# A change to a kernel

A Trainium2 kernel in Tile. Each change is traced through the code before it is run; then its result is given, and at the end why.

## The inputs

From the reference program:

~~~python
D_MODEL = 2048
BATCH = 1
SEQ = 512
DEPTH = 1
ATTN_WIDTH = D_MODEL // 2
ATTN_HEAD_DIM = 128
ATTN_HEADS = ATTN_WIDTH // ATTN_HEAD_DIM
DILATED_BRANCHES = ((128, 1), (512, 4), (2048, 16))
ROPE_THETA = 500000.0
ROPE_DIM = ATTN_HEAD_DIM // 4
HG_WIDTH = D_MODEL - ATTN_WIDTH
HG_EXPAND = 128
HG_HEADS = HG_WIDTH // HG_EXPAND
HG_CHUNK = 64
MIX_WIDTH = ATTN_WIDTH + HG_WIDTH
IN_COLS = 3 * ATTN_WIDTH + 4 * HG_WIDTH
D_FF = 4 * D_MODEL
N_MOD = 6
EPS = 1e-6
kernel_name = 'hybrid_dilated_attn_hgrn2_block'
_drawn_inputs = setup_inputs
def setup_inputs(seed: int = 0) -> dict:
    key = jax.random.key(seed)
    ks = jax.random.split(key, 20)
    f32 = jnp.float32
    nrm = lambda k, shape, scale: jax.random.normal(k, shape, f32) * scale
    gain = lambda k, shape: 1.0 + 0.05 * jax.random.normal(k, shape, f32)
    x = jax.random.normal(ks[0], (BATCH, SEQ, D_MODEL), f32)
    c = jax.random.normal(ks[1], (BATCH, D_MODEL), f32)
    positions = (jnp.arange(SEQ, dtype=jnp.int32)[None, :]
                 + jax.random.randint(ks[2], (BATCH, 1), 0, 4096, dtype=jnp.int32))
    return {
        'x': x,
        'c': c,
        'positions': positions,
        'norm1_w': gain(ks[3], (DEPTH, D_MODEL)),
        'w_ada': nrm(ks[4], (DEPTH, D_MODEL, N_MOD * D_MODEL), 0.5 * D_MODEL ** -0.5),
        'b_ada': nrm(ks[5], (DEPTH, N_MOD * D_MODEL), 0.02),
        'w_in': nrm(ks[6], (DEPTH, D_MODEL, IN_COLS), D_MODEL ** -0.5),
        'q_norm_w': gain(ks[7], (DEPTH, ATTN_HEAD_DIM)),
        'k_norm_w': gain(ks[8], (DEPTH, ATTN_HEAD_DIM)),
        'attn_out_norm_w': gain(ks[9], (DEPTH, ATTN_WIDTH)),
        'hg_lb_logits': nrm(ks[10], (DEPTH + 1, HG_WIDTH), 0.5),
        'hg_norm_w': gain(ks[11], (DEPTH, HG_EXPAND)),
        'w_out': nrm(ks[12], (DEPTH, MIX_WIDTH, D_MODEL), MIX_WIDTH ** -0.5),
        'norm2_w': gain(ks[13], (DEPTH, D_MODEL)),
        'w_ff1': nrm(ks[14], (DEPTH, D_MODEL, D_FF), D_MODEL ** -0.5),
        'w_ff2': nrm(ks[15], (DEPTH, D_FF, D_MODEL), D_FF ** -0.5),
    }
def setup_inputs(seed=0):
    import zlib
    import numpy as np
    out = dict(_drawn_inputs(seed))
    spreads = {}
    factors = {'norm1_w': 4.863,
     'q_norm_w': 8.0,
     'k_norm_w': 8.0,
     'attn_out_norm_w': 31.162,
     'hg_lb_logits': 7.483,
     'hg_norm_w': 7.366,
     'norm2_w': 8.0}
    for name, (base, spread) in spreads.items():
        noise = np.random.default_rng([zlib.crc32(name.encode()), seed]).standard_normal(out[name].shape)
        drawn = base * np.exp(spread * noise) if base else spread * noise
        out[name] = __import__('jax').numpy.asarray(drawn.astype(out[name].dtype))
    for name, factor in factors.items():
        out[name] = (out[name] * factor).astype(out[name].dtype)
    return out
~~~

## The kernel

This version passes the check below. Parts that the changes do not touch are left out, as marked.

~~~python
from contextlib import ExitStack
import concourse.bass as bass
import concourse.tile as tile
from concourse import mybir
from concourse._compat import with_exitstack
from concourse.masks import make_identity
F32 = mybir.dt.float32
F32R = mybir.dt.float32r
I32 = mybir.dt.int32
AF = mybir.ActivationFunctionType
ALU = mybir.AluOpType
AX = mybir.AxisListType
P = 128
D = 2048
S = 512
NK = D // P
NT = S // P
AH = 8
HH = 8
DH = 128
FF = 4 * D
EPS = 1e-6
MAGIC = 12582912.0
# ... lines 24 to 27 left out
NLEV = 6
QS = float(DH) ** -0.5
def _split(nc, pool, src, n=512, eng=None):
    hi = pool.tile([P, 512], F32R, name="whi", tag="whi")[:, 0:n]
    lo = pool.tile([P, 512], F32R, name="wlo", tag="wlo")[:, 0:n]
    nc.scalar.copy(hi, src)
    (eng or nc.vector).tensor_tensor(lo, src, hi.bitcast(F32), op=ALU.subtract)
    return hi, lo
@with_exitstack
def hybrid_block(ctx, tc, x, c, positions, norm1_w, w_ada, b_ada, w_in, q_norm_w, k_norm_w,
# ... lines 38 to 48 left out
    const = ctx.enter_context(tc.tile_pool(name="const", bufs=1))
    pw = ctx.enter_context(ExitStack())
    wr = pw.enter_context(tc.tile_pool(name="wr", bufs=4))
    pa = ctx.enter_context(ExitStack())
    ca = pa.enter_context(tc.tile_pool(name="ca", bufs=1))
    dr = ctx.enter_context(tc.tile_pool(name="dr", bufs=1, space=bass.MemoryType.DRAM))
    ps = ctx.enter_context(tc.tile_pool(name="ps", bufs=4, space=bass.MemoryType.PSUM))
    def bank(name, tag="bg"):
        return ps.tile([P, 512], F32, name=name, tag=tag)
    ident = const.tile([P, P], F32, name="ident")
    make_identity(nc, ident)
    mhalf = const.tile([P, 32], F32, name="mhalf")
    pool.memset(mhalf, -0.5)
    crow = ca.tile([P, P], F32, name="crow", tag="rows")
# ... lines 63 to 67 left out
    n1c = const.tile([P, NK], F32, name="n1c")
    dve.tensor_copy(n1c, ps_c[:, NK:2 * NK])
    bcol = const.tile([P, 96], F32, name="bcol")
    dve.tensor_copy(bcol, ps_c[:, 2 * NK:P])
    sc = const.tile([P, NK], F32, name="sc")
    sig_ready = act.activation(sc, ps_c[:, 0:NK], AF.Sigmoid)
    sc_ready = dve.tensor_tensor(sc, ps_c[:, 0:NK], sc, op=ALU.mult)
    rows = ca.tile([P, P], F32, name="rows", tag="rows")
    pool.memset(rows, 0.0)
    posi = ca.tile([NT, P], I32, name="posi")
# ... lines 78 to 82 left out
    cols = const.tile([P, 48], F32, name="cols")
    n2c, aoc, hgc, posc = cols[:, 0:16], cols[:, 16:24], cols[:, 40:41], cols[:, 44:48]
    rw = ca.tile([P, 2, 32], F32, name="rw")
    wcol = ca.tile([P, 2], F32, name="wcol")
# ... lines 87 to 90 left out
    lnc_sb = ca.tile([P, 512], F32, name="lnc_sb")
    pool.dma_start(lnc_sb, lnc)
    hgm = ca.tile([P, NLEV, 32], F32, name="hgm")
    pool.dma_start(hgm, hgmask.rearrange("p (l t) -> p l t", t=32))
    ifq = ca.tile([P, 16], F32, name="ifq")
    pool.dma_start(ifq, inv_freq.broadcast_to([P, 16]))
    def gemv(view, vec, col0, n=512, early=False):
        accs = [(work("acc") if early else gv.tile([P, 512], F32, name="acc"))[:, 0:n] for _ in range(2)]
        nk = 512 // n
        for k0 in range(0, NK, nk):
            raw = spare.pop(0) if early and spare else slot("araw") if early else gv.tile([P, 512], F32, name="araw", bufs=4)
# ... lines 102 to 111 left out
    def run_all(g):
        for _ in g:
            pass
        return gemv.acc
    def to_cols(accs, dst):
        nb = accs[0].shape[1] // P
        parts = 1 if nb == 4 else 2
# ... lines 119 to 129 left out
    g1c = const.tile([P, NK], F32, name="g1c")
    s1c = const.tile([P, NK], F32, name="s1c")
    g2c = const.tile([P, NK], F32, name="g2c")
    s2c = const.tile([P, NK], F32, name="s2c")
    gcol = const.tile([P, NK], F32, name="gcol")
    def mod_cols(kind, b, dst, nw, n=512, early=False):
        for _ in gemv(ada_v, sc, kind * D + b * n, n, early):
            yield
        nb = n // P
        d = dst[:, b * nb:(b + 1) * nb]
        yield from to_cols(gemv.acc, d)
        dve.tensor_tensor(d, d, bcol[:, kind * NK + b * nb:kind * NK + (b + 1) * nb], op=ALU.add)
        if nw is not None:
            mod_cols.last = dve.scalar_tensor_tensor(d, d, 1.0, nw[:, b * nb:(b + 1) * nb], op0=ALU.add, op1=ALU.mult)
        yield
    def mod_rows(kind, dst):
        col = gcol
        for b in range(4):
            yield from mod_cols(kind, b, col, None)
        yield
        pr = bank("pr")
        pe.transpose(pr[0:NK, 0:P], col, ident)
        row = work("row")
        act.copy(row[0:NK, 0:P], pr[0:NK, 0:P])
        nc.sync.dma_start(dst.rearrange("o (r p) -> (o r) p", p=P), row[0:NK, 0:P])
        yield
    def load_w(view, k0, c0, n=512, eng=None, ahead=True, raws=None):
        with tc.high_priority() if ahead else ExitStack():
            raw = wr.tile([P, 2, n], F32, name="wraw", tag="raw", bufs=4)
            nc.sync.dma_start(raw, view[:, k0:k0 + 2, c0:c0 + n])
            if raws is not None:
                raws[:] = [raw[:, 0], raw[:, 1]]
            return [_split(nc, wr, raw[:, j], n, eng if j else None) for j in range(2)]
    def tok_mm(banks, hi, lo, whi, wlo, first, last):
        for ti in range(NT):
            ts = slice(ti * P, (ti + 1) * P)
            pe.matmul(banks[ti], lhsT=hi[:, ts], rhs=whi, start=first, stop=False)
            pe.matmul(banks[ti], lhsT=hi[:, ts], rhs=wlo, start=False, stop=False)
            pe.matmul(banks[ti], lhsT=lo[:, ts], rhs=whi, start=False, stop=last)
    def ch_mm(banks, hi, lo, whi, wlo, first, last):
        for j in range(len(banks)):
            js = slice(j * P, (j + 1) * P)
            pe.matmul(banks[j], lhsT=whi[:, js], rhs=hi, start=first, stop=False)
            pe.matmul(banks[j], lhsT=whi[:, js], rhs=lo, start=False, stop=False)
            pe.matmul(banks[j], lhsT=wlo[:, js], rhs=hi, start=False, stop=last)
    def rstd_of(dst, ss, n, inv_n):
        dve.tensor_scalar(dst, ss, inv_n, EPS, op0=ALU.mult, op1=ALU.add)
        pool.tensor_tensor(dst, dst, mhalf[:, 0:n], op=ALU.pow)
    io = pa.enter_context(tc.tile_pool(name="io", bufs=30))
    pk = ctx.enter_context(ExitStack())
    gv = pk.enter_context(tc.tile_pool(name="gv", bufs=2))
    wk = pk.enter_context(tc.tile_pool(name="wk", bufs=8))
    atp = pk.enter_context(tc.tile_pool(name="atp", bufs=1))
    sm = pk.enter_context(tc.tile_pool(name="sm", bufs=4))
    edge = ctx.enter_context(tc.tile_pool(name="edge", bufs=1, side="right"))
    edge.tile([P, 24], F32, name="edge_pad")
    ph = ctx.enter_context(ExitStack())
    hp = ph.enter_context(tc.tile_pool(name="hp", bufs=1, side="right"))
    def slot(name, dt=F32):
        return io.tile([P, 512], dt, name=name, tag="io")
    def work(name, dt=F32):
        return wk.tile([P, 512], dt, name=name, tag="wk")
    def pair(i):
        return [hp.tile([P, S], F32R, name=f"{c}{i}", tag=f"{c}{i}") for c in ("hi", "lo")]
    def split_to(hl, src):
        act.copy(hl[0], src)
        dve.tensor_tensor(hl[1], src, hl[0].bitcast(F32), op=ALU.subtract)
# ... lines 197 to 200 left out
    for _ in range(8):
        next(first_scale)
    xs = [[slot("xs") for _ in range(4)] for _ in range(NT)]
    ssx = sm.tile([P, NT, 4], F32, name="ssx", bufs=1)
    rx = sm.tile([P, NT], F32, name="rx", bufs=1)
    for q in range(4):
        for ti in range(NT):
            nc.sync.dma_start(xs[ti][q], x_t[:, ti, q * 512:(q + 1) * 512])
    for q in range(4):
        for ti in range(NT):
# ... lines 211 to 221 left out
    spare.extend(hp.tile([P, 512], F32, name="araw", tag=f"{c}{k}") for k in range(8, NK) for c in ("hi", "lo"))
    for _ in range(8):
        next(second_scale)
    xnT = []
    for q in range(4):
        for ti in range(NT):
# ... lines 228 to 231 left out
        for j in range(4):
# ... lines 233 to 237 left out
            xnT.append(t)
    def first_groups(c_f, c_q, before, after):
        bt = [bank("prj", tag="mm") for _ in range(4)]
        bc = [bank("prc") for _ in range(2)]
# ... lines 242 to 251 left out
    def scale_block(k0):
        if k0 == 0:
            run_all(second_scale)
        elif k0 < 14:
            run_all(mod_cols(1, k0 // 2 + 1, g1c, n1c, 256, True))
        for k in (k0, k0 + 1):
            scaled(k)
    def shift_start(k0):
        if k0 == 14:
            for _ in range(12):
                bg_step()
    shift_done, behind = set(), []
    def shift_gen(b):
        yield from mod_cols(0, b, s1c, None, 512, True)
        shift_done.add(b)
    def shift_block(k0):
        behind.extend((k0, k0 + 1))
        for _ in range(8):
            bg_step()
        while k0 == NK - 2 and len(shift_done) < 4:
            bg_step()
        for k in [k for k in behind if k // 4 in shift_done]:
            shifted(k)
            behind.remove(k)
    def scaled(k):
        for l, t in zip((hhi, hlo), pair(k)):
            l.append(t)
        act.activation(xnT[k], xnT[k], AF.Copy, scale=g1c[:, k:k + 1])
        act.copy(hhi[k], xnT[k])
        dve.tensor_tensor(hlo[k], xnT[k], hhi[k].bitcast(F32), op=ALU.subtract)
    def shifted(k):
        act.activation(hhi[k], xnT[k], AF.Identity, bias=s1c[:, k:k + 1])
        act.activation(xnT[k], xnT[k], AF.Identity, bias=s1c[:, k:k + 1])
        dve.tensor_tensor(hlo[k], xnT[k], hhi[k].bitcast(F32), op=ALU.subtract)
    bgw = []
    def bg_step():
        while bgw:
            try:
                return next(bgw[0])
            except StopIteration:
                bgw.pop(0)
    tasks = []
    def tick(n=1):
        for _ in range(n):
            while tasks:
                try:
                    next(tasks[0])
                    break
                except StopIteration:
                    tasks.pop(0)
    owed = [0.0]
    def project(c0, mm, rate=1.85, after=None):
        banks = [bank("prj", tag="mm") for _ in range(4)]
        for k0 in range(0, NK, 2):
# ... lines 306 to 319 left out
    def split_mix():
        if len(mixp) == NK or mix[korder[len(mixp)]] is None:
            return False
        mixp.append(pair(len(mixp)))
        split_to(mixp[-1], mix[korder[len(mixp) - 1]])
        return True
    def split_early(k):
        if k >= 8 and len(mixp) < k - 1:
            split_mix()
    def evac(banks, name):
        ts = []
        for ti in range(NT):
            t = slot(name)
            with tc.high_priority():
                act.copy(t, banks[ti])
            ts.append(t)
        return ts
    def qk_norm(ts, i, rs):
        for ti in range(NT):
            jk = wk.tile([P, 512], F32, name="jk", tag="ev", bufs=2)
# ... lines 340 to 344 left out
            r = sm.tile([P, 4, 4, 16], F32, name="rot", bufs=2)
# ... lines 346 to 355 left out
        if i == 1:
            for ti in range(NT):
                for h in range(4):
                    hs = slice(h * DH, (h + 1) * DH)
                    act.activation(ts[ti][:, hs], ts[ti][:, hs], AF.Copy, scale=rs[:, ti, h:h + 1])
                yield
    def qk(c0, name, i):
        ts = evac(project(c0, tok_mm), name)
        rs = sm.tile([P, NT, 4], F32, name=f"rs{i}", bufs=2)
        bgw.insert(0, qk_norm(ts, i, rs))
        return ts if i else (ts, rs)
    def attention(qr, ks, vs):
        qs, rsq = qr
        place = {3: (0, 0), 2: (1, 0), 0: (1, 384), 1: (2, 0)}
        def heads_t(h):
            tT = []
            for i, src in enumerate((qs, ks)):
                pt = bank("ptq")
                for ti in range(NT):
                    pe.transpose(pt[:, ti * P:(ti + 1) * P], src[ti][:, h * DH:(h + 1) * DH], ident)
                t = work("qT")
                act.activation(t, pt, AF.Copy, scale=wcol[:, i:i + 1])
                tT.append(t)
            return tT
        def scores(h, qT, kT):
            lsum = sm.tile([P, NT], F32, name="lsum")
            m = sm.tile([P, NT], F32, name="m")
            ps_s = [bank("pscore") for _ in range(3)]
            s_sb = [work("s_sb") for _ in range(3)]
            for ti in (3, 2, 0, 1):
                n = (ti + 1) * P
                b, o = place[ti]
                pe.matmul(ps_s[b][:, o:o + n], lhsT=qT[:, ti * P:(ti + 1) * P], rhs=kT[:, 0:n], start=True, stop=True)
            for ti in (3, 2, 0, 1):
                n = (ti + 1) * P
# ... lines 391 to 399 left out
        def weights_t(s_sb):
            p_sb = []
            for b, tis in enumerate(((3,), (2, 0), (1,))):
                pT = bank("pT")
                p_sb.append(work("p_sb"))
                for ti in tis:
                    o = place[ti][1]
                    for sj in range(ti + 1):
                        c = slice(o + sj * P, o + (sj + 1) * P)
                        pe.transpose(pT[:, c], s_sb[b][:, c], ident)
                n = 256 if b == 2 else 512
                act.copy(p_sb[b][:, 0:n], pT[:, 0:n])
            return p_sb
        def values(h, p_sb, lsum):
            hs = slice(h * DH, (h + 1) * DH)
            po = bank("po")
            for ti in range(NT):
                b, o = place[ti]
                for sj in range(ti + 1):
                    pe.matmul(po[:, ti * P:(ti + 1) * P], lhsT=p_sb[b][:, o + sj * P:o + (sj + 1) * P],
                              rhs=vs[sj][:, hs], start=sj == 0, stop=sj == ti)
            dve.reciprocal(lsum, lsum)
            for ti in range(NT):
                dve.tensor_scalar(qs[ti][:, hs], po[:, ti * P:(ti + 1) * P], lsum[:, ti:ti + 1], None, op0=ALU.mult)
# ... lines 424 to 438 left out
    def attention_out(aos):
        ssa = sm.tile([P, NT, 2], F32, name="ssa", bufs=1)
        ra = sm.tile([P, NT], F32, name="ra", bufs=1)
        for ti in range(NT):
            for u in range(2):
                jk = wk.tile([P, 512], F32, name="jk", tag="ev", bufs=2)
# ... lines 445 to 455 left out
    def to_mix(k, src, hs, wcol):
        pt = bank("ptm")
        for ti in range(NT):
            pe.transpose(pt[:, ti * P:(ti + 1) * P], src[ti][:, hs], ident)
        mix[k] = slot("mix")
        act.activation(mix[k], pt, AF.Identity, scale=wcol)
    at_bufs = []
    def forget(hd, src, f, bias=0.0):
        act.activation(f, src, AF.Sigmoid, bias=bias)
        dve.tensor_scalar(f, f, omlb[:, hd:hd + 1], lb[:, hd:hd + 1], op0=ALU.mult, op1=ALU.add)
    def hgrn_q(ht):
        qb = project(3072 + ht * 512, ch_mm)
        qs = []
        for h in range(4):
            q = slot("gq")
            with tc.high_priority():
                act.copy(q, qb[h])
            qs.append(q)
        for q in qs:
            sg = wk.tile([P, 512], F32, name="sg", tag="ev", bufs=2)
# ... lines 476 to 478 left out
        return qs
    def blocks32(dst, lhs, rhs):
        for b in range(16):
            r0 = (b % 4) * 32
            bs = slice(b * 32, b * 32 + 32)
            pe.matmul(dst[r0:r0 + 32, (b // 4) * 32:(b // 4) * 32 + 32], lhsT=lhs[:, bs], rhs=rhs[:, bs],
                      start=True, stop=True)
    def hgrn_head(h, f, q, vs, ss):
        hs = slice(h * DH, (h + 1) * DH)
        AT = at_bufs[h % 2]
        far_sb = atp.tile([P, 6, P], F32, name="far_sb")
# ... lines 490 to 492 left out
        near = sm.tile([P, 4, 32], F32, name="near", bufs=2)
        def level(L):
            with tc.high_priority(offset=400):
                return level_ops(L)
        def level_ops(L):
# ... lines 498 to 500 left out
            if L == 1:
                dve.tensor_copy(zv[:, :, 0], kv[:, :, 0])
            else:
                dve.tensor_tensor(zv[:, :, 0], kv[:, :, 0], sv[:, :, 0], op=ALU.mult)
            dve.tensor_tensor(zv[:, :, 1], qv[:, :, 1], pv[:, :, 1], op=ALU.mult)
            if L < 256:
                if L == 1:
                    pool.memset(Sx, 1.0)
                    dve.tensor_copy(sv[:, :, 0], pv[:, :, 1])
                else:
                    dve.tensor_tensor(sv[:, :, 0], sv[:, :, 0], pv[:, :, 1, L - 1:L].broadcast_to([P, n, L]), op=ALU.mult)
                dve.tensor_tensor(pv[:, :, 1], pv[:, :, 1], pv[:, :, 0, L - 1:L].broadcast_to([P, n, L]), op=ALU.mult)
            return z
        def masked(src, l0, nl):
            mt = work("mt")[:, 0:nl * P].rearrange("p (l b t) -> p l b t", l=nl, t=32)
            for l in range(nl):
                dve.tensor_tensor(mt[:, l], src[:, l], hgm[:, l0 + l:l0 + l + 1].broadcast_to([P, 4, 32]), op=ALU.mult)
            if nl == 4:
                dve.tensor_tensor(mt[:, 0:2], mt[:, 0:2], mt[:, 2:4], op=ALU.add)
            return mt
# ... lines 521 to 545 left out
        for b in range(8):
            r0 = (b % 2) * 64
            c0 = (b // 2) * 32
            pe.matmul(pC[r0:r0 + 32, c0:c0 + 32], lhsT=z[:, b * 64:b * 64 + 32], rhs=z[:, b * 64 + 32:b * 64 + 64],
                      start=True, stop=True)
        z = zn
        yield
        zn = level(128)
        for b in range(4):
            pe.matmul(pC[0:64, P + b * 64:P + 64 + b * 64], lhsT=z[:, b * P:b * P + 64],
                      rhs=z[:, b * P + 64:b * P + P], start=True, stop=True)
        p32 = pC.rearrange("p (b t) -> p b t", t=32)
        act.copy(AT[0:32, :, 32:64], p32[0:32, 0:4])
        act.copy(AT[64:96, :, 96:128], p32[64:96, 0:4])
        act.copy(AT[0:64, :, 64:128], pC.rearrange("p (b t) -> p b t", t=64)[0:64, 2:6])
        z = zn
        yield
        zn = level(256)
        pD = bank("pD")
        for u in range(2):
            pe.matmul(pD[:, u * P:(u + 1) * P], lhsT=z[:, u * 256:u * 256 + P], rhs=z[:, u * 256 + P:u * 256 + 2 * P],
                      start=True, stop=True)
        act.copy(far_sb[:, 0:2].rearrange("p b t -> p (b t)"), pD[:, 0:256])
        z = zn
        yield
        pE = bank("pE")
        for u in range(2):
            pe.matmul(pE[:, u * 256:(u + 1) * 256], lhsT=z[:, u * P:(u + 1) * P], rhs=z[:, 256:512], start=True, stop=True)
        act.copy(far_sb[:, 2:6].rearrange("p b t -> p (b t)"), pE)
        yield
        tile_of = {(i, i): AT[:, i] for i in range(4)}
        for i, at in enumerate(((0, 1), (2, 3), (0, 2), (0, 3), (1, 2), (1, 3))):
            tile_of[at] = far_sb[:, i]
        po = bank("pho")
        for ti in range(NT):
            for sj in range(ti + 1):
                pe.matmul(po[:, ti * P:(ti + 1) * P], lhsT=tile_of[(sj, ti)], rhs=vs[sj][:, hs],
                          start=sj == 0, stop=sj == ti)
        act.copy(f, po)
        for ti in range(NT):
            t = slice(ti * P, (ti + 1) * P)
            act.activation(q[:, t], f[:, t], AF.Square, accum_out=ss[:, h, ti:ti + 1])
        yield
    def hgrn(fs, qs, vs, rs):
        ss = sm.tile([P, 4, NT], F32, name="hss", bufs=2)
        for h in range(4):
            yield from hgrn_head(h, fs[h], qs[h], vs, ss)
        rstd_of(rs.rearrange("p t h -> p (t h)"), ss.rearrange("p t h -> p (t h)"), 16, 1.0 / DH)
    def hg_gate(ht):
        gb = project(6144 + ht * 512, tok_mm, after=split_early if ht else None)
        gs = []
        for ti in range(NT):
            g = slot("gg")
            with tc.high_priority():
                act.copy(g, gb[ti])
            gs.append(g)
        for g in gs:
            sg = wk.tile([P, 512], F32, name="sg", tag="ev", bufs=2)
# ... lines 604 to 607 left out
    def hg_out(ht, gs, os_, rs):
        for _ in range(3):
            yield
        for h in range(4):
            hs = slice(h * DH, (h + 1) * DH)
            for ti in range(NT):
                dve.scalar_tensor_tensor(gs[ti][:, hs], os_[h][:, ti * P:(ti + 1) * P], rs[:, h, ti:ti + 1],
                                         gs[ti][:, hs], op0=ALU.mult, op1=ALU.mult)
            yield
            to_mix(8 + ht * 4 + h, gs, hs, hgc)
    for b in range(4):
        bgw.append(shift_gen(b))
    later = []
    gate1 = dr.tile([1, D], F32, name="gate1")
    gate2 = dr.tile([1, D], F32, name="gate2")
    later.append(mod_rows(2, gate1))
    for b in range(4):
        later.append(mod_cols(4, b, g2c, n2c))
        later.append(mod_cols(3, b, s2c, None))
    for i in range(2):
        at = ca.tile([P, 4, P], F32, name=f"AT{i}")
        pool.memset(at, 0.0)
        at_bufs.append(at)
    def keep(banks, name, scale=1.0):
        ts = []
        for b in banks:
            t = slot(name)
            act.activation(t, b, AF.Copy, scale=scale)
            ts.append(t)
        return ts
    def shift_through(col0):
        yield from gemv(win_v, s1c, col0, early=col0 < 4096 + 512)
        col = sm.tile([P, 8], F32, name="scol", bufs=2)
        yield from to_cols(gemv.acc, col[:, 0:4])
        for h in range(4):
            if col0 == 3072:
                dve.tensor_scalar(col[:, 4 + h:5 + h], col[:, h:h + 1], QS, None, op0=ALU.mult)
                sg = wk.tile([P, 512], F32, name="sg", tag="ev", bufs=2)
                act.activation(sg, hq0[h], AF.Sigmoid, scale=1.0 / QS, bias=col[:, h:h + 1])
                dve.scalar_tensor_tensor(hq0[h], hq0[h], col[:, 4 + h:5 + h], sg, op0=ALU.add, op1=ALU.mult)
            else:
                f, hd = ((f0, h), (f1, 4 + h))[(col0 - 4096) // 512]
                forget(hd, f[h], f[h], col[:, h:h + 1])
# ... lines 651 to 655 left out
    with tc.issue_after(mod_cols.last.ins):
        posf = ca.tile([NT, P], F32, name="posf")
        dve.tensor_copy(posf, posi)
        ps_v = bank("ps_v")
        pe.transpose(ps_v[:, 0:P], rows, ident)
        pe.transpose(ps_v[:, P:P + NT], posf, ident[0:NT, 0:NT])
        dve.tensor_copy(cols[:, 0:41], ps_v[:, 0:41])
        dve.tensor_copy(posc, ps_v[:, P:P + NT])
        lbm = ca.tile([P, 8], F32, name="lbm")
        lbe = ca.tile([P, 16], F32, name="lbe")
        lb = ca.tile([P, 8], F32, name="lb")
        omlb = ca.tile([P, 8], F32, name="omlb")
# ... lines 668 to 676 left out
        rot_w = ca.tile([P, 2, 4, NT, 16], F32, name="rot_w")
# ... lines 678 to 680 left out
        for ti in range(NT):
# ... lines 682 to 684 left out
        for e in (20, 10, 0):
# ... lines 686 to 689 left out
            if e:
                dve.scalar_tensor_tensor(rem, k, -PI2 * u, rem, op0=ALU.mult, op1=ALU.add)
            turns.append((k, u))
        for part in (PI2_1, PI2_2, PI2_3):
            for k, u in turns:
# ... lines 695 to 715 left out
    hrs = [sm.tile([P, 4, NT], F32, name=f"hrs{i}", bufs=1) for i in range(2)]
# ... lines 717 to 719 left out
    bgw[:] = later
    tasks.append(hgrn(f0, hq0, hv0, hrs[0]))
    q0 = qk(0, "aq", 0)
    k0_ = qk(1024, "ak", 1)
    v0 = evac(project(2048, tok_mm), "av")
    tasks.append(attention(q0, k0_, v0))
    hq1 = hgrn_q(1)
    hv1 = evac(project(5120 + 512, tok_mm), "gi")
    tasks.append(hgrn(f1, hq1, hv1, hrs[1]))
    q1 = qk(512, "aq", 0)
    k1 = qk(1024 + 512, "ak", 1)
    v1 = evac(project(2048 + 512, tok_mm), "av")
    tasks.append(attention(q1, k1, v1))
    gs = hg_gate(0)
    tasks.append(hg_out(0, gs, f0, hrs[0]))
    tasks.append(attention_out((q0[0], q1[0])))
    gs = hg_gate(1)
    tasks.append(hg_out(1, gs, f1, hrs[1]))
    while bgw:
        bg_step()
    def project_out(q, rate, after):
        banks = [bank("prj", tag="bg" if q % 2 and i < 2 else "mm") for i in range(4)]
        for i0 in range(0, NK, 2):
            for j, (whi, wlo) in enumerate(load_w(wout_v, korder[i0], q * 512)):
                i = i0 + j
                while q == 0 and len(mixp) <= i:
                    if not split_mix():
                        tick()
                while q == 0 and split_mix():
                    pass
                tok_mm(banks, *mixp[i], whi, wlo, i == 0, i == NK - 1)
                tick()
                owed[0] += rate
                while owed[0] >= 1.0:
                    bg_step()
                    owed[0] -= 1.0
                after(i)
        return banks
    def nothing(i):
        pass
    banks = project_out(0, 0, nothing)
    while tasks:
        tick()
    pk.close()
    pa.close()
    up = pw.enter_context(tc.tile_pool(name="up", bufs=1))
    xr = pw.enter_context(tc.tile_pool(name="xr", bufs=4))
    up_ = ctx.enter_context(ExitStack())
    gp = up_.enter_context(tc.tile_pool(name="gp", bufs=1))
    x1p = up_.enter_context(tc.tile_pool(name="x1p", bufs=1))
    gv = up_.enter_context(tc.tile_pool(name="gv2", bufs=2))
    wk = gv
    gate1_bc = gp.tile([P, D], F32, name="gate1_bc", tag="gate")
    for q in range(4):
        qs_ = slice(q * 512, (q + 1) * 512)
        nc.sync.dma_start(gate1_bc[:, qs_], gate1[:, qs_].broadcast_to([P, 512]))
    bgw.append(mod_rows(5, gate2))
    x1 = [[x1p.tile([P, 512], F32, name=f"x1_{ti}_{q}") for q in range(4)] for ti in range(NT)]
    x1d = dr.tile([S, D], F32, name="x1d").rearrange("(t p) d -> p t d", p=P)
    ss2 = const.tile([P, NT, 4], F32, name="ss2")
    r2 = const.tile([P, NT], F32, name="r2")
    uT = [up.tile([P, S], F32, name=f"u{k}") for k in range(NK)]
    h2 = [None] * NK
    def x1_transposed(q, tag):
        yield
        yield
        for j in range(4):
            k = q * 4 + j
            pt = bank("pt2", tag=tag)
            for ti in range(NT):
                pe.transpose(pt[:, ti * P:(ti + 1) * P], x1[ti][q][:, j * P:(j + 1) * P], ident)
            act.activation(uT[k], pt, AF.Copy, scale=g2c[:, k:k + 1])
            yield
    def u_split(k):
        if k < 12:
            h2[k] = pair(k)
            split_to(h2[k], uT[k])
    def residual(q, banks):
        qs_ = slice(q * 512, (q + 1) * 512)
        with tc.high_priority():
            for ti in range(NT):
                dve.tensor_tensor(x1[ti][q], banks[ti], gate1_bc[:, qs_], op=ALU.mult)
        for ti in range(NT):
            t = x1[ti][q]
            dve.tensor_tensor(t, t, xin[ti], op=ALU.add)
            act.activation(xin[ti], t, AF.Square, accum_out=ss2[:, ti, q:q + 1])
            pool.dma_start(x1d[:, ti, qs_], t)
    for q in range(4):
        xin = []
        for ti in range(NT):
            t = xr.tile([P, 512], F32, name="xin", tag="x")
            act.dma_start(t, x_t[:, ti, q * 512:(q + 1) * 512])
            xin.append(t)
        if q:
            banks = project_out(q, 1.7, u_split if q == 3 else nothing)
        residual(q, banks)
        tasks.append(x1_transposed(q, "bg" if q < 3 else "mm"))
    while bgw:
        bg_step()
    dve.tensor_reduce(r2, ss2, axis=AX.X, op=ALU.add)
    rstd_of(r2, r2, NT, 1.0 / D)
    def first_hidden():
        banks = [bank("f1") for _ in range(4)]
        accs = [gv.tile([P, 512], F32, name="acc") for _ in range(2)]
        rbc = gv.tile([P, 512], F32, name="rbc", bufs=1)
        raws = []
        for k0 in range(0, NK, 2):
            for j, (whi, wlo) in enumerate(load_w(ff1_v, k0, 0, 512, None, raws=raws)):
# ... lines 828 to 832 left out
                if k < 2:
                    dve.tensor_scalar(accs[k], raws[j], s2c[:, k:k + 1], None, op0=ALU.mult)
                else:
                    dve.scalar_tensor_tensor(accs[k % 2], raws[j], s2c[:, k:k + 1], accs[k % 2], op0=ALU.mult, op1=ALU.add)
                if 2 <= k < 8:
                    tick()
                if k == 8:
                    pr = bank("prow", tag="mm")
                    for ti in range(NT):
                        pe.transpose(pr[:, ti * P:(ti + 1) * P], r2[:, ti:ti + 1].broadcast_to([P, P]), ident)
                    act.copy(rbc, pr)
                if k >= 8:
                    for i in range((k - 8) * 2, (k - 8) * 2 + 2):
                        if i <= k:
                            h2_finish(i, rbc)
        bias = sm2
        run_all(to_cols(accs, bias))
        for j in range(4):
            r = xr.tile([P, 512], F32, name="relu", tag="x")
            dve.tensor_tensor(r, banks[j], rbc, op=ALU.mult)
            act.activation(r, r, AF.Relu, bias=bias[:, j:j + 1])
            yield r
    def h2_finish(k, rbc):
        dve.tensor_tensor(uT[k], uT[k], rbc, op=ALU.mult)
        act.activation(h2[k][0], uT[k], AF.Identity, bias=s2c[:, k:k + 1])
        act.activation(uT[k], uT[k], AF.Identity, bias=s2c[:, k:k + 1])
        dve.tensor_tensor(h2[k][1], uT[k], h2[k][0].bitcast(F32), op=ALU.subtract)
    def hidden(g):
        banks = [bank("f1", tag="mm" if g % 2 else "bg") for _ in range(4)]
        for k0 in range(0, NK, 2):
            for j, (whi, wlo) in enumerate(load_w(ff1_v, k0, g * 512)):
                k = k0 + j
                ch_mm(banks, *h2[k], whi, wlo, k == 0, k == NK - 1)
                if k >= 4:
                    tick()
        for j in range(4):
            r = xr.tile([P, 512], F32, name="relu", tag="x")
            act.activation(r, banks[j], AF.Relu)
            yield r
    NG = FF // 512
    FORMS = 7
    PLAIN = 4
    KG = 4
    def forms_in_dram(name, n):
        return [dr.tile([n * FORMS * P, 512], F32, name=f"{name}_{c}d").rearrange("(g i p) n -> g i p n", i=FORMS, p=P)
                for c in ("hi", "lo")]
    fparts, hparts = forms_in_dram("f", NG), forms_in_dram("h", KG)
    def make_forms(fs, dst, g, stage):
        a21, a11, a22, a12, s1, s2, s4 = (fs[:, i] for i in range(FORMS))
        dve.tensor_tensor(s1, a21, a22, op=ALU.add)
        dve.tensor_tensor(a21, a11, a21, op=ALU.subtract)
        dve.tensor_tensor(s2, s1, a11, op=ALU.subtract)
        dve.tensor_tensor(s4, a12, s2, op=ALU.subtract)
        yield
        for a, b in ((0, 2), (2, 4), (4, 6), (6, 7)):
            hi, lo = (stage()[:, 0:b - a] for _ in range(2))
            act.copy(hi, fs[:, a:b])
            dve.tensor_tensor(lo, fs[:, a:b], hi.bitcast(F32), op=ALU.subtract)
            for d, t in zip(dst, (hi, lo)):
                pool.dma_start(d[g, a:b].rearrange("i p n -> p i n"), t.rearrange("p i a t -> p i (a t)").bitcast(F32))
            yield
    def block(fs, j):
        return fs[:, j % 2 * 2:j % 2 * 2 + 2, j // 2]
    def halves(t):
        return t.rearrange("p (s t) -> p s t", t=256)
    def plain_forms():
        return stg.tile([P, FORMS, 2, 256], F32, name="fs", bufs=1)
    def plain_stage():
        return stg.tile([P, 2, 2, 256], F32R, name="part", bufs=7)
    def input_forms(u):
        fs = plain_forms()
        for j in range(4):
            act.copy(block(fs, j), halves(uT[4 * u + j]))
        yield
        yield from make_forms(fs, hparts, u, plain_stage)
    sm2 = const.tile([P, 4], F32, name="f1bias")
    st_ = ctx.enter_context(ExitStack())
    for g in range(PLAIN):
        rs = list(hidden(g) if g else first_hidden())
        if g == 0:
            up_.close()
            stg = st_.enter_context(tc.tile_pool(name="stg", bufs=1, reuse_waits="tile"))
        fs = plain_forms()
        for j, r in enumerate(rs):
            dve.tensor_tensor(block(fs, j), halves(r), halves(r), op=ALU.mult)
        for _ in make_forms(fs, fparts, g, plain_stage):
            pass
        if g == 0:
            tasks.extend(input_forms(u) for u in range(KG))
    while tasks:
        tick()
    st_.close()
    pw.close()
    ph.close()
    s_ = {}
    pools = {}
    for n, b in (("raw12", 4), ("spl3", 1), ("s15", 1), ("raw22", 4), ("spl1", 1), ("spl2", 1), ("s67", 1), ("raw21", 4),
                 ("fs2", 1), ("stA", 3), ("raw11", 4), ("spl0", 1), ("stB", 1), ("fp", 4)):
        pools[n] = ctx.enter_context(tc.tile_pool(name=n, bufs=b, reuse_waits="tile"))
        if n[0:2] in ("s1", "s6"):
            for i in n[1:3]:
                for t in range(2):
                    s_[int(i), t] = pools[n].tile([P, 512], F32, name=f"s{i}{t}")
    res_ = ctx.enter_context(ExitStack())
    res = res_.enter_context(tc.tile_pool(name="res", bufs=1, side="right", reuse_waits="tile"))
# ... lines 938 to 940 left out
    NC = NG // KG
    kept = {}
    def operand(src, c, i):
        def load(t, d, g):
            n = t.shape[1]
            pool.dma_start(t.rearrange("p g a t -> p g (a t)").bitcast(F32),
                           d[g:g + n, slot_of[i]].rearrange("g p n -> p g n"))
            return t
        if src is hparts and i in (4, 2):
            if i not in kept:
                kept[i] = [load(res.tile([P, KG, 2, 256], F32R, name=f"R{n}{i}"), d, 0) for d, n in zip(src, "hl")]
            return [[t[:, u] for u in range(KG)] for t in kept[i]]
        out_ = [[], []]
        for h in range(0, KG, 2):
            for o, d, n in zip(out_, src, "hl"):
                t = load(pools["fp"].tile([P, 2, 2, 256], F32R, name=f"F{n}"), d, KG * c + h)
                o.extend(t[:, u] for u in range(2))
        return out_
    def weights(view, g0, c0, order):
        w = {}
        second = ((1, 1), (0, 1)) if order[1] == 3 else ((0, 1), (1, 1))
        with tc.high_priority():
            for e, n in ((0, 0), *second, (1, 0)):
                for u in range(KG):
                    w[u, e, n] = raw = pools[f"raw{e + 1}{n + 1}"].tile([P, 2, 512], F32, name="raw2")
                    nc.sync.dma_start(raw, view[:, g0 + u, e, :, c0 + n * 512:c0 + (n + 1) * 512])
        return w
    split_done = []
    def sum_of(dst, a, b, first):
        with tc.issue_after(split_done[7].ins) if first else ExitStack():
            dve.tensor_tensor(dst, a, b, op=ALU.subtract)
    def part(i, u, w, first):
        b11, b12, b21, b22 = (w[u, e, n] for e in range(2) for n in range(2))
        if i == 5:
            sum_of(b11, b12, b11, first)
        if i == 6:
            sum_of(b11, b22, b11, first)
        if i == 7:
            sum_of(b12, b22, b12, first)
        if i == 4:
            sum_of(b11, b11, b21, first)
        src = {1: b11, 5: b11, 6: b11, 4: b11, 7: b12, 2: b21, 3: b22}[i]
        hi = pools[f"spl{u}"].tile([P, 2, 512], F32R, name="vhi")
        lo = pools[f"spl{u}"].tile([P, 2, 512], F32R, name="vlo")
        act.copy(hi, src)
        split_done.append(dve.tensor_tensor(lo, src, hi.bitcast(F32), op=ALU.subtract))
        return hi, lo
    def product(i, src, c, w, tag, by_tile, first, early):
        banks = [bank("f2", tag=tag) for _ in range(2)]
        fh, fl = operand(src, c, i)
        def mm(u, whi, wlo, ts_):
            for a in range(2):
                for t in ts_:
                    ts = slice(t * P, (t + 1) * P)
                    first, end = u + a == 0, u + a == KG
                    pe.matmul(banks[t], lhsT=fh[u][:, a, ts], rhs=whi[:, a], start=first, stop=False)
                    pe.matmul(banks[t], lhsT=fh[u][:, a, ts], rhs=wlo[:, a], start=False, stop=False)
                    pe.matmul(banks[t], lhsT=fl[u][:, a, ts], rhs=whi[:, a], start=False, stop=end)
        if by_tile:
            ws = [part(i, u, w, first) for u in range(KG)]
            for t in range(2):
                for u in range(KG):
                    mm(u, *ws[u], (t,))
        else:
            for u in range(KG):
                with tc.high_priority() if early else ExitStack():
                    ws = part(i, u, w, first)
                mm(u, *ws, range(2))
                tick()
        return banks
    staged = [0]
    def stage():
        staged[0] += 1
        return pools["stB" if staged[0] % 4 == 0 else "stA"].tile([P, 2, 2, 256], F32R, name="part2")
    def turn(b, n):
        fs = pools["fs2"].tile([P, FORMS, 2, 256], F32, name="fs2")
        for j in (0, 2, 1, 3):
            pt = bank("pt3")
            for ti in range(NT):
                pe.transpose(pt[:, ti * P:(ti + 1) * P], s_[((5, 7), (6, 1))[ti // 2][1 - n], ti % 2][:, j * P:(j + 1) * P],
                             ident)
            act.activation(block(fs, j), halves(pt), AF.Relu)
            if j >= 2:
                v = fs[:, (j - 2) * 2:(j - 2) * 2 + 2]
                act.activation(v, v, AF.Square)
        yield
        yield from make_forms(fs, fparts, 2 * b + n, stage)
    def combine(i, t, b, third):
        s1, s5, s6, s7 = (s_[j, t] for j in (1, 5, 6, 7))
        if i in (1, 5):
            act.copy(s_[i, t], b)
        if i == 6:
            dve.tensor_tensor(s6, s1, b, op=ALU.add)
        if i == 7:
            dve.tensor_tensor(s7, s6, b, op=ALU.add)
            dve.tensor_tensor(s6, s6, s5, op=ALU.add)
            dve.tensor_tensor(s5, s5, s7, op=ALU.add)
            if third:
                dve.tensor_tensor(s6, s6, third[t], op=ALU.add)
        if i == 3 and not third:
            dve.tensor_tensor(s6, s6, b, op=ALU.add)
        if i == 4:
            dve.tensor_tensor(s7, s7, b, op=ALU.subtract)
        if i == 2:
            dve.tensor_tensor(s1, s1, b, op=ALU.add)
    def turned(b, n):
        tasks.append(turn(b, n))
        while len(tasks) > 1:
            tick()
        tick()
    for b in range(PLAIN // 2, NG // 2):
        first = b == PLAIN // 2
        w = weights(ff1_s, 0, b * 1024, first_order if first else order)
        third = None
        for j, i in enumerate(first_order if first else order):
            banks = product(i, hparts, 0, w, "bg" if first and j < 2 else "mm", False, first, first and j < 2)
            if first and i == 3:
                third = banks
                continue
            if i == 1 and not first:
                turned(b - 1, 0)
            for t in range(2):
                combine(i, t, banks[t], third)
            if i == 4:
                turned(b, 1)
    while len(tasks):
        tick()
    res_.close()
    late = ctx.enter_context(tc.tile_pool(name="late", bufs=1, side="right", reuse_waits="tile"))
    accs7 = {(i, t): late.tile([P, 512], F32, name=f"a{i}{t}") for i in (3, 4, 2) for t in range(2)}
    for i, o in ((1, 5), (5, 6), (6, 1), (7, 7)):
        for t in range(2):
            accs7[i, t] = s_[o, t]
    sums = {(r, n, t): late.tile([P, 512], F32, name=f"d{r}{n}{t}") for r in range(2) for n in range(2) for t in range(2)}
    gates = []
    def gated(y, q, r, n, t):
        d = sums[r, n, t]
        dve.tensor_tensor(y, y, gates[q][:, n], op=ALU.mult)
        dve.tensor_tensor(d, d, y, op=ALU.add)
    def place(q, r, n, t):
        return slice(2 - 2 * r + t, 3 - 2 * r + t), slice(q * 1024 + n * 512, q * 1024 + (n + 1) * 512)
    def residual_in(q):
        if not gates:
            t = pools["fs2"].tile([P, FORMS, 2, 256], F32, name="gate2", tag="fs2")
            gates.extend(t[:, 2 * i:2 * i + 2].rearrange("p i a t -> p i (a t)") for i in range(2))
        act.dma_start(gates[q], gate2[:, q * 1024:(q + 1) * 1024].rearrange("o (n c) -> o n c", n=2)
                      .broadcast_to([P, 2, 512]))
        for (r, n, t), d in sums.items():
            ti, cs = place(q, r, n, t)
            act.dma_start(d, x1d[:, ti, cs].rearrange("p o n -> p (o n)"))
    def store(q, r, n, t):
        ti, cs = place(q, r, n, t)
        nc.sync.dma_start(o_t[:, ti, cs].rearrange("p o n -> p (o n)"), sums[r, n, t])
    def finish(q, i, t, b):
        A = {j: accs7[j, t] for j in order}
# ... lines 1096 to 1104 left out
            dve.tensor_tensor(A[6], A[6], A[5], op=ALU.add)
            dve.tensor_tensor(A[5], A[5], A[7], op=ALU.add)
            gated(A[5], q, 1, 1, t)
            store(q, 1, 1, t)
        if i == 3:
            dve.tensor_tensor(A[3], A[3], A[6], op=ALU.add)
            gated(A[3], q, 0, 1, t)
            store(q, 0, 1, t)
        if i == 4:
            dve.tensor_tensor(A[4], A[7], A[4], op=ALU.subtract)
            gated(A[4], q, 1, 0, t)
            store(q, 1, 0, t)
        if i == 2:
            dve.tensor_tensor(A[1], b, gates[q][:, 0], op=ALU.mult)
            dve.tensor_tensor(sums[0, 0, t], sums[0, 0, t], A[1], op=ALU.add)
            store(q, 0, 0, t)
    for q in range(2):
        for c in range(NC):
            w = weights(ff2_s, c * KG, q * 1024, order)
            for j, i in enumerate(order):
                banks = product(i, fparts, c, w, "mm", i == 2 and c == NC - 1, False, False)
                if q + c + j == 0:
                    turned(NG // 2 - 1, 0)
                for t in range(2):
                    if c == 0:
                        done = act.copy(accs7[i, t], banks[t])
                    elif c < NC - 1:
                        dve.tensor_tensor(accs7[i, t], accs7[i, t], banks[t], op=ALU.add)
                    else:
                        finish(q, i, t, banks[t])
            if c == 0:
                with tc.issue_after(done.ins):
                    residual_in(q)
    ordered.close()
_INS = ['x', 'c', 'positions', 'norm1_w', 'w_ada', 'b_ada', 'w_in', 'q_norm_w', 'k_norm_w', 'attn_out_norm_w',
        'hg_lb_logits', 'hg_norm_w', 'w_out', 'norm2_w', 'w_ff1', 'w_ff2']
_OUTS = [((1, S, D), 'float32')]
def _constants():
    import numpy as np
    t = np.arange(P)[:, None]
    s = np.arange(P)[None, :]
    blocks = []
    for d in (3, 2, 1, 0):
        dist = d * P + t - s
        cnt = ((dist >= 0) & (dist <= 128)).astype(np.float64)
        cnt += (dist >= 0) & (dist % 4 == 0)
        cnt += (dist >= 0) & (dist % 16 == 0)
        blocks.append(np.where(cnt > 0, np.log(np.maximum(cnt, 1.0)), -1e30))
    lnc = np.concatenate(blocks, axis=1).astype(np.float32)
    s = np.arange(32)[:, None]
    t = np.arange(32)[None, :]
    lev = [s == t]
    for L in (1, 2, 4, 8, 16):
        lev.append((s // (2 * L) == t // (2 * L)) & (s % (2 * L) < L) & (t % (2 * L) >= L))
    m = np.stack(lev, axis=1).astype(np.float32).reshape(32, NLEV * 32)
    inv = (500000.0 ** (-np.arange(16, dtype=np.float64) * 2.0 / 32)).astype(np.float32)[None]
    return {"lnc": lnc, "hgmask": np.tile(m, (4, 1)), "inv_freq": inv}
def _program(arrays):
    import concourse.bacc as bacc
    nc = bacc.Bacc("TRN2", target_bir_lowering=False, num_devices=1)
    args = [nc.dram_tensor(n, a.shape, mybir.dt.from_np(a.dtype), kind="ExternalInput").ap()
            for n, a in arrays.items()]
    args.append(nc.dram_tensor("out_0_dram", _OUTS[0][0], F32, kind="ExternalOutput").ap())
    with tile.TileContext(nc, schedule_with_timeline_sim=True) as tc:
        hybrid_block(tc, *args)
    return nc
def kernel(**inputs):
    import numpy as np
    from concourse.bass_utils import run_bass_kernel_spmd
    arrays = {f"in_{n}_dram": np.ascontiguousarray(inputs[n]) for n in _INS}
    arrays.update({f"in_{n}_dram": np.ascontiguousarray(a) for n, a in _constants().items()})
    nc = _program(arrays)
    r = run_bass_kernel_spmd(nc, [arrays], core_ids=[0])
    return r.results[0]["out_0_dram"]
~~~

## The check

Each version is built for the chip and then run in the instruction-level simulator with its race detector on. The run must end, and the outputs must be finite and agree with the reference within bounds. A version can fail by a data race, a semaphore race, a deadlock, NaN or inf, wrong values, a read of memory that it has not written, or a refusal by the build. The simulator fills memory that was never written with NaN and refuses most reads of bytes that still belong to an earlier tile. Tile gives a tile its slot at its first write; tiles of one tag take their slots in the order in which the code first writes them, while other ready work may be reordered; a deadlock over slots is found when the kernel is built.

## Change 1, to the kernel above

~~~diff
--- before.py
+++ after.py
@@ -863,7 +863,7 @@
             for j, (whi, wlo) in enumerate(load_w(ff1_v, k0, g * 512)):
                 k = k0 + j
                 ch_mm(banks, *h2[k], whi, wlo, k == 0, k == NK - 1)
-                if k >= 4:
+                if 2 <= k < 14:
                     tick()
         for j in range(4):
             r = xr.tile([P, 512], F32, name="relu", tag="x")
@@ -877,7 +877,7 @@
         return [dr.tile([n * FORMS * P, 512], F32, name=f"{name}_{c}d").rearrange("(g i p) n -> g i p n", i=FORMS, p=P)
                 for c in ("hi", "lo")]
     fparts, hparts = forms_in_dram("f", NG), forms_in_dram("h", KG)
-    def make_forms(fs, dst, g, stage):
+    def make_forms(fs, dst, g, stage, in_place=False):
         a21, a11, a22, a12, s1, s2, s4 = (fs[:, i] for i in range(FORMS))
         dve.tensor_tensor(s1, a21, a22, op=ALU.add)
         dve.tensor_tensor(a21, a11, a21, op=ALU.subtract)
@@ -885,7 +885,8 @@
         dve.tensor_tensor(s4, a12, s2, op=ALU.subtract)
         yield
         for a, b in ((0, 2), (2, 4), (4, 6), (6, 7)):
-            hi, lo = (stage()[:, 0:b - a] for _ in range(2))
+            hi = stage()[:, 0:b - a]
+            lo = fs[:, a:b].bitcast(F32R) if in_place else stage()[:, 0:b - a]
             act.copy(hi, fs[:, a:b])
             dve.tensor_tensor(lo, fs[:, a:b], hi.bitcast(F32), op=ALU.subtract)
             for d, t in zip(dst, (hi, lo)):
@@ -1012,23 +1013,23 @@
     def stage():
         staged[0] += 1
         return pools["stB" if staged[0] % 4 == 0 else "stA"].tile([P, 2, 2, 256], F32R, name="part2")
-    def turn(b, n):
+    def turn(b, n, cs):
         fs = pools["fs2"].tile([P, FORMS, 2, 256], F32, name="fs2")
         for j in (0, 2, 1, 3):
             pt = bank("pt3")
             for ti in range(NT):
-                pe.transpose(pt[:, ti * P:(ti + 1) * P], s_[((5, 7), (6, 1))[ti // 2][1 - n], ti % 2][:, j * P:(j + 1) * P],
+                pe.transpose(pt[:, ti * P:(ti + 1) * P], cs[((5, 7), (6, 1))[ti // 2][1 - n]][ti % 2][:, j * P:(j + 1) * P],
                              ident)
             act.activation(block(fs, j), halves(pt), AF.Relu)
             if j >= 2:
                 v = fs[:, (j - 2) * 2:(j - 2) * 2 + 2]
                 act.activation(v, v, AF.Square)
         yield
-        yield from make_forms(fs, fparts, 2 * b + n, stage)
-    def combine(i, t, b, third):
-        s1, s5, s6, s7 = (s_[j, t] for j in (1, 5, 6, 7))
+        yield from make_forms(fs, fparts, 2 * b + n, stage, True)
+    def combine(i, t, b, cs, third):
+        s1, s5, s6, s7 = (cs[j][t] for j in (1, 5, 6, 7))
         if i in (1, 5):
-            act.copy(s_[i, t], b)
+            act.copy(cs[i][t], b)
         if i == 6:
             dve.tensor_tensor(s6, s1, b, op=ALU.add)
         if i == 7:
@@ -1043,34 +1044,39 @@
             dve.tensor_tensor(s7, s7, b, op=ALU.subtract)
         if i == 2:
             dve.tensor_tensor(s1, s1, b, op=ALU.add)
-    def turned(b, n):
-        tasks.append(turn(b, n))
+    def turned(*a):
+        tasks.append(turn(*a))
         while len(tasks) > 1:
             tick()
         tick()
+    def after(cs):
+        return {1: cs[5], 5: cs[6], 6: cs[1], 7: cs[7]}
+    cs = {i: [s_[i, t] for t in range(2)] for i in (1, 5, 6, 7)}
     for b in range(PLAIN // 2, NG // 2):
         first = b == PLAIN // 2
         w = weights(ff1_s, 0, b * 1024, first_order if first else order)
         third = None
+        if not first:
+            before, cs = cs, after(cs)
         for j, i in enumerate(first_order if first else order):
             banks = product(i, hparts, 0, w, "bg" if first and j < 2 else "mm", False, first, first and j < 2)
             if first and i == 3:
                 third = banks
                 continue
-            if i == 1 and not first:
-                turned(b - 1, 0)
+            if i == 5 and not first:
+                turned(b - 1, 0, before)
             for t in range(2):
-                combine(i, t, banks[t], third)
+                combine(i, t, banks[t], cs, third)
             if i == 4:
-                turned(b, 1)
+                turned(b, 1, cs)
     while len(tasks):
         tick()
     res_.close()
     late = ctx.enter_context(tc.tile_pool(name="late", bufs=1, side="right", reuse_waits="tile"))
     accs7 = {(i, t): late.tile([P, 512], F32, name=f"a{i}{t}") for i in (3, 4, 2) for t in range(2)}
-    for i, o in ((1, 5), (5, 6), (6, 1), (7, 7)):
+    for i, ts in after(cs).items():
         for t in range(2):
-            accs7[i, t] = s_[o, t]
+            accs7[i, t] = ts[t]
     sums = {(r, n, t): late.tile([P, 512], F32, name=f"d{r}{n}{t}") for r in range(2) for n in range(2) for t in range(2)}
     gates = []
     def gated(y, q, r, n, t):
@@ -1123,8 +1129,8 @@
             w = weights(ff2_s, c * KG, q * 1024, order)
             for j, i in enumerate(order):
                 banks = product(i, fparts, c, w, "mm", i == 2 and c == NC - 1, False, False)
-                if q + c + j == 0:
-                    turned(NG // 2 - 1, 0)
+                if q + c == 0 and i == 5:
+                    turned(NG // 2 - 1, 0, cs)
                 for t in range(2):
                     if c == 0:
                         done = act.copy(accs7[i, t], banks[t])
~~~

### Trace

1. The hunks, in order.
 - `hidden`: the tick window goes from `k >= 4` to `2 <= k < 14`. It touches `tasks`, and through them `fs` (bufs=1) and `part` (bufs=7).
 - `make_forms`: gains `in_place=False`. `hi` and `lo` are now separate statements.
 - `lo` becomes `fs[:, a:b].bitcast(F32R)` when in place, otherwise a stage tile.
 - `turn`: gains `cs`, reads `cs[...]` instead of `s_`, and passes `True`. It touches `fs2`, `stA`, `stB` and the "bg" banks.
 - `combine`: s1, s5, s6, s7 come from `cs`.
 - `turned(*a)`, `after(cs)` and the initial `cs` are added. In the `b` loop `before, cs = cs, after(cs)` rotates names, and the n=0 turn moves from i == 1 to i == 5.
 - `accs7` takes four entries from `after(cs)`.
 - ff2 loop: the last turn moves from the first product to i == 5 of q = 0, c = 0.

2. Tick window. Old count: k = 4..15, 12 ticks. New count: k = 2..13, 12 ticks. The count matters because `plain_forms` has bufs=1 and the main loop takes a new `fs` after each `hidden(g)`. Could an `input_forms` task be cut in the middle?
 - One task yields once after its copies, once after the sums, and four times in the part loop: 6 yields.
 - At g=1, ticks 1 to 6 run task 0. Tick 7 meets StopIteration, pops it and runs task 1 to its first yield. Tick 12 leaves task 1 at its last yield, with all its work traced.
 - Task 0 may be preceded by the exhausted `x1_transposed` generator. `first_hidden` ticks 6 times and that generator has 2 + 4 yields. Popping it costs no tick, because `tick` loops after the pop.
 - At g=2 tasks 2 and 3 go the same way. At g=3 nothing is left but a pop.
 Every `fs` is fully used before the next is first written. The earlier start at k=2 still follows the complete `for _ in make_forms(fs, fparts, g, plain_stage)` of the previous group.

3. Non-in-place `make_forms`. `hi = stage()...` then `lo = ... stage()...` takes tiles in the same hi, lo order as the old generator expression. Eight `part` tiles per call rotate over 7 slots, each released by its own DMA. Unchanged.

4. In-place parts. For (0,2): `act.copy(hi, fs[:, 0:2])` reads fs, then `dve.tensor_tensor(lo, fs[:, 0:2], hi.bitcast(F32), op=ALU.subtract)` writes the same bytes.
 - Is a form needed later destroyed? s1, s2, s4 and a21 are all computed before the first yield. Each later group reads only its own slice: (2,4), (4,6), (6,7). No.
 - Is the overlap safe on VectorE? Output element and first input element share one address in one order. The Trainium skill's page on VectorE's perf modes places the overlap hazard in the 2-port modes, where one tensor is split over both ports, and says `tensor_tensor` has no 2-port mode. The operands are 4-byte SBUF ones, so this runs at 1×.
 - Shapes: `stage()[:, 0:1]` and `fs[:, 6:7]` are both [128,1,2,256]. The output dtype is F32R, as before, so the rounding is the same. The DMA views lo as F32, so it does not cast.
 - The ScalarE read before the VectorE overwrite goes through the same tile, so Tile orders it as a WAR.

5. Lifetime of `fs2` (bufs=1). The tile is now also a DMA source for four stores. The next `turn` first writes it in `act.activation(block(fs, j), ...)`, which must wait for those stores. Could that wait close a circle? The stores need only the subtracts, and the subtracts need `hi`. `hi` needs a stage slot freed by earlier stores. None of these needs the next fs2 tile. `turned` also drains the previous task by `while len(tasks) > 1: tick()` before the next tile is created.

6. Stage slots. The counter now advances 4 per turn: tiles 1, 2, 3 in stA (bufs=3), tile 4 in stB (bufs=1). Tile 5 returns to stA's first slot, whose store belongs to the previous turn. The pools are sized as before, so there is no space growth.

7. Product order. `order` and `first_order` are left out. What do the printed lines force?
 - `part`: 1 reads b11 before 5 overwrites it; 6 overwrites 5's b11; 4 needs b11 after 6.
 - `combine`: 6 writes s6 from s1; 7 uses s5 and s6; 3 (not first) adds to s6 and so follows 6; 2 adds to s1 and must follow 6's read of s1.
 - So 1 < 5 < 6 < 7 holds, with 3, 4 and 2 after 6. The turn at i == 4 needs a finished s5 and s6, so 7 and 3 precede 4.

8. Rotation, first trips. b=2: cs = {1:S1, 5:S5, 6:S6, 7:S7}. At i=4, `turned(2, 1, cs)` takes index 0 of (5,7) and (6,1): S5 and S6. Its final tick runs the new generator at least to its first yield, so all transposes are traced. i=2 finishes S1.
 b=3: before = the old dict, cs = {1:S5, 5:S6, 6:S1, 7:S7}.
 - i=1 copies into S5. Its last readers, the transposes of turn(2,1), are already traced.
 - i=5: `turned(2, 0, before)` reads S7 and S1 ahead of `combine`. Were they overwritten? S7 is next written at i=7, S1 (now cs[6]) at i=6. Neither has run. Then combine copies into S6, already read by turn(2,1).
 - i=6 writes S1 = S5 + b, after the transposes of S1. i=7 writes S7 and updates S1 and S6.
 The old and new values do not meet.

9. Middle and last trips. b=4: {1:S6, 5:S1, 6:S5, 7:S7}; turn(3,0) reads S7 and before[1]=S5, which is cs[6] and still unwritten. b=5 returns to the start mapping. b=7: {1:S6, 5:S1, 6:S5, 7:S7}. Generators receive the dict object and the rebinding makes a new one, so a suspended turn keeps its map; it only reads it before its first yield anyway.

10. Handover to ff2. `after(cs)` gives accs7[1]=cs[5], [5]=cs[6], [6]=cs[1], [7]=cs[7], the rotation of step 8. At q=0, c=0: i=1 writes cs[5], already read by turn(7,1). At i=5, `turned(7, 0, cs)` reads cs[7] and cs[1] before the copy into cs[6], and before 6 and 7 write them. It runs once, since `q + c == 0`.

11. Does group 14 reach DRAM in time? c=0 reads groups 0..3; groups 12..15 are read at c=3. After its first step the turn has five more yields, and each non-by-tile product ticks 4 times. Five products remain in c=0: 20 ticks. Thus the stores are traced before c=3 and also before `residual_in(0)` takes the "gate2" tile under tag fs2. The middle groups are stored by i=5 of the next block plus a few ticks, far ahead of ff2. The loads of `operand` go through the DRAM tiles.

12. PSUM. "mm" and "bg" hold four banks each. product(5) holds two mm banks while the turn takes bg banks, which wait on nothing in mm. `third`'s bg banks are last read at i=7 of b=2, before any turn.

13. Names. `cs` inside `store` and `residual_in` is local to them. `after` in `project` and `project_out` is a parameter. `combine(i, t, banks[t], cs, third)` matches its signature, and all three `turned` calls pass b, n and a dict.

14. Weighing. No fault was found in dependencies, slots, operands or values. The riskiest new access is the write of the next block's product 1 into the old s5 while turn(b-1, 0) is still to come. It is closed by that turn's reading only 7 and 1 through `[1 - n]`. The remaining risk is in the hidden orders and in the builder's scheduling. The forecast is a pass.

Verdict before the run: it passes the check (chance of passing: 91 in 100).

### Result

The version passed the check. It also gave the right result on a Trainium2 chip.

## Why change 1 passed

A near version deadlocked:

~~~text
DeadlockException: Deadlock detected!
Tile raw2_12794 (needed by I-12795, InstDMACopy from kernel.py::967) is waiting for a slot of tag 'raw2' (without tag= or offset=, a tile's tag is its name) of pool 'raw11' (bufs=4); all of that tag's slots are held by raw2_12172, raw2_12174, raw2_12176, raw2_12178.
Tile fs_11390 (needed by I-11391, InstTensorTensor from kernel.py::918) is waiting for a slot of tag 'fs' (without tag= or offset=, a tile's tag is its name) of pool 'stg' (bufs=1); all of that tag's slots are held by fs_11361.
[cut]
~~~

From that version to this one:

~~~diff
--- before.py
+++ after.py
@@ -864,5 +864,5 @@
                 k = k0 + j
                 ch_mm(banks, *h2[k], whi, wlo, k == 0, k == NK - 1)
-                if k >= 2:
+                if 2 <= k < 14:
                     tick()
         for j in range(4):
~~~

The tight place is the tick window in `hidden`, because `plain_forms` gives tag "fs" one slot (`bufs=1`). An `input_forms` task has 6 yields: one after its copies, one after the sums and four in the part loop. `if 2 <= k < 14:` gives 12 ticks per group, exactly two whole tasks, so no task stands half traced when the group takes its own `fs`.

The near version's `if k >= 2:` gives 14. At g=1, tick 13 starts the third task, which fills its `fs`, and tick 14 traces its sums. Then `dve.tensor_tensor(block(fs, j), halves(r), halves(r), op=ALU.mult)` wants the slot. The message shows this: fs_11390, needed by an InstTensorTensor, waits for fs_11361. An `input_forms` tile is first written by `act.copy`, so the waiter is the group's tile; the holder is likely the third task's.

fs_11361 needs its later part copies, whose `part` tiles follow the group's eight in code order, and those need fs_11390. That closes the circle. The deciding rule, stated with the check, is that tiles of one tag are first written in code order. The raw2 wait in `raw11` belongs to a later phase and is likely a consequence.

The trace in hindsight. Step 2 decided it: it counted 6 yields per task and 12 ticks, and placed the last tick on the second task's last yield. Recounted, k = 2..13 is 12, and the exhausted `x1_transposed` generator costs no tick. Step 7's "3, 4 and 2 after 6" holds for the blocks it qualifies with "(not first)"; the first block keeps product 3 in `third`. It rests on the left-out orders, inferred from printed lines. Step 14 ranked the rotation of `cs` as riskiest, whereas the near run shows the tick window to be the tight spot, which step 2 had already closed. The result settles, for this build and this chip run, the doubts over the hidden orders, the in-place `lo` and the rotated accumulators.

To carry over. When a change shifts how many ticks advance background generators that share a one-slot tag with the main loop, count ticks against yields per task, and check that no task is left holding the slot when the main loop takes its next tile.
